# A change to a kernel

A Trainium2 kernel in raw Bass. Each change is traced through the code before it is run; then its result is given, and at the end why.

## The inputs

From the reference program:

~~~python
D_MODEL = 1024
BATCH = 1
SEQ = 1024
DEPTH = 2
CTX_LEN = 256
GRID_W = 64
HEAD_DIM = 64
GROUP_W = D_MODEL // 4
N_FOURIER_HEADS = GROUP_W // HEAD_DIM
N_Q_HEADS = GROUP_W // HEAD_DIM
N_KV_HEADS = 2
Q_PER_KV = N_Q_HEADS // N_KV_HEADS
KV_W = N_KV_HEADS * HEAD_DIM
WINDOW = 128
ATTN_BLOCK = 128
POOL_WINDOWS = (2, 4, 8, 16)
POOL_CH = GROUP_W // len(POOL_WINDOWS)
N_SGU_HEADS = 4
SGU_HEAD = GROUP_W // N_SGU_HEADS
SGU_CHUNK = 128
N_EXPERT_GROUPS = 4
EXPERTS_PER_GROUP = 8
N_EXPERTS = N_EXPERT_GROUPS * EXPERTS_PER_GROUP
TOP_K_FINE = 2
D_EXPERT = D_MODEL // 2
MOE_BLOCK = 128
ROPE_BASE = 10000.0
LN_EPS = 1e-6
NEG_INF = -1e30
RES_ALPHA = (2 * DEPTH) ** 0.25
INIT_BETA = (8 * DEPTH) ** -0.25
COL_FOURIER = 0
COL_Q = COL_FOURIER + GROUP_W
COL_K = COL_Q + N_Q_HEADS * HEAD_DIM
COL_V = COL_K + KV_W
COL_POOL = COL_V + KV_W
COL_U = COL_POOL + GROUP_W
COL_G = COL_U + GROUP_W
D_IN = COL_G + GROUP_W
kernel_name = 'hybrid_parallel_heads_flow_backbone'
def setup_inputs(seed: int = 0) -> dict:
    key = jax.random.key(seed)
    ks = jax.random.split(key, 24)
    f32 = jnp.float32
    L, D = DEPTH, D_MODEL
    def nrm(k, shape, fan_in, gain=1.0):
        return jax.random.normal(k, shape, f32) * (gain * fan_in ** -0.5)
    def std(k, shape, s=1.0):
        return jax.random.normal(k, shape, f32) * s
    return {
        'x': std(ks[0], (BATCH, SEQ, D)),
        'c': std(ks[1], (BATCH, D)),
        'ctx': std(ks[2], (BATCH, CTX_LEN, D)),
        'c_ctx': std(ks[3], (D,)),
        'w_ada': nrm(ks[4], (L, D, 6 * D), D, 0.5),
        'b_ada': std(ks[5], (L, 6 * D), 0.02),
        'w_in': nrm(ks[6], (L, D, D_IN), D),
        'w_fourier': nrm(ks[7], (L, GROUP_W, GROUP_W), GROUP_W),
        'attn_sink': std(ks[8], (L, N_Q_HEADS)),
        'w_pool': nrm(ks[9], (L, len(POOL_WINDOWS), POOL_CH, POOL_CH), POOL_CH),
        'pool_scale': 1.0 + std(ks[10], (L, GROUP_W), 0.1),
        'w_sgu': nrm(ks[11], (L, N_SGU_HEADS, SGU_CHUNK, SGU_CHUNK), SGU_CHUNK),
        'b_sgu': 1.0 + std(ks[12], (L, N_SGU_HEADS, SGU_CHUNK), 0.1),
        'w_out': nrm(ks[13], (L, D, D), D, INIT_BETA),
        'ln1_g': 1.0 + std(ks[14], (L, D), 0.1),
        'ln1_b': std(ks[15], (L, D), 0.02),
        'w_router_group': nrm(ks[16], (L, D, N_EXPERT_GROUPS), D),
        'w_router_expert': nrm(ks[17], (L, D, N_EXPERT_GROUPS, EXPERTS_PER_GROUP), D),
        'w_exp_gate': nrm(ks[18], (L, N_EXPERTS, D, D_EXPERT), D),
        'w_exp_up': nrm(ks[19], (L, N_EXPERTS, D, D_EXPERT), D),
        'w_exp_down': nrm(ks[20], (L, N_EXPERTS, D_EXPERT, D), D_EXPERT, INIT_BETA),
        'ln2_g': 1.0 + std(ks[21], (L, D), 0.1),
        'ln2_b': std(ks[22], (L, D), 0.02),
    }
def setup_inputs(seed=0):
    import zlib
    import numpy as np
    out = dict(_drawn_inputs(seed))
    spreads = {}
    factors = {'ctx': 8.0,
     'c_ctx': 4.513,
     'b_ada': 5.105,
     'attn_sink': 52.038,
     'pool_scale': 7.255,
     'b_sgu': 8.0}
    for name, (base, spread) in spreads.items():
        noise = np.random.default_rng([zlib.crc32(name.encode()), seed]).standard_normal(out[name].shape)
        drawn = base * np.exp(spread * noise) if base else spread * noise
        out[name] = jnp.asarray(drawn.astype(out[name].dtype))
    for name, factor in factors.items():
        out[name] = (out[name] * factor).astype(out[name].dtype)
    return out
~~~

## The kernel

This version passes the check below. Parts that the changes do not touch are left out, as marked.

~~~python
from contextlib import ExitStack
import numpy as np
import concourse.bass as bass
from concourse import mybir
F32 = mybir.dt.float32
I32 = mybir.dt.int32
BF16 = mybir.dt.bfloat16
ALU = mybir.AluOpType
ACT = mybir.ActivationFunctionType
AX = mybir.AxisListType.X
P = 128
HP = P // 2
# ... lines 13 to 25 left out
NG, EPG = 4, 8
NE = NG * EPG
NR = NG + NE
NTURNS = 28
# ... lines 30 to 33 left out
NEG = -1e30
# ... lines 35 to 37 left out
K_ID, K_TRI, K_ONE, K_ROT, K_CD, K_SD = (i * P for i in range(6))
# ... lines 39 to 42 left out
K_EW = K_GW + NG
K_IOTA = K_EW + EPG
# ... lines 45 to 50 left out
def constant_tables():
# ... lines 52 to 67 left out
    before = np.where(r[None, :] >= r[:, None], 0, NEG)
    after = np.where(r[None, :] <= r[:, None], 0, NEG)
# ... lines 70 to 102 left out
class Steps:
    def __init__(self, sem):
        self.sem, self.n, self.base = sem, 0, 0
    def up(self):
        self.n += 1
        return 1
    def at(self):
        return self.base + self.n
    def enter(self, i, per):
        self.base, self.start, self.per = i * per, self.n, per
    def leave(self, times):
        assert self.n - self.start == self.per, (self.n - self.start, self.per)
        self.base, self.n = 0, self.start + times * self.per
# ... lines 116 to 125 left out
def semaphores(nc, ctx, suffix):
# ... lines 127 to 131 left out
    def sem(name):
        taken.append(nc.alloc_semaphore(name + suffix))
        return taken[-1]
# ... lines 135 to 147 left out
def rows_stats(nc, v, s, src, r):
    nc.vector.memset(r.spare[:, :], 0.0)
    for j in range(src.shape[-1] // r.w):
        nc.vector.bn_stats(r.stats[:, j, :], src[:, j * r.w:(j + 1) * r.w]).then_inc(s.sem, s.up())
    v.wait_ge(s.sem, s.at())
# ... lines 153 to 158 left out
def combine(nc, v, s, g, t, ya, yb, g2, lng, lnb, r, used, dst):
# ... lines 160 to 162 left out
    nc.vector.tensor_tensor(ya, ya, g2, ALU.mult).then_inc(s.sem, s.up())
    v.wait_ge(s.sem, s.at())
    nc.vector.scalar_tensor_tensor(ya, x, ALPHA, ya, ALU.mult, ALU.add).then_inc(s.sem, s.up())
    v.wait_ge(s.sem, s.at())
    rows_stats(nc, v, s, ya, r)
    v.wait_ge(r.var_ready, t + 1)
    nc.vector.scalar_tensor_tensor(ya, ya, r.mv[:, 0:1], lng, ALU.subtract, ALU.mult).then_inc(s.sem, s.up())
    v.wait_ge(s.sem, s.at())
    v.wait_ge(r.rstd_ready, t + 1)
    return nc.vector.scalar_tensor_tensor(dst if dst is not None else x, ya, r.rstd[:, :], lnb, ALU.mult, ALU.add)
def take_wait(pool, waited):
    pool.nop().then_inc(waited, 1)
# ... lines 175 to 178 left out
def project_first(nc, g, m):
# ... lines 180 to 184 left out
    with ExitStack() as ctx:
        sb = lambda n, s, dt=F32: ctx.enter_context(nc.sbuf_tensor(f"{n}_{l}", s, dt))
        sem = semaphores(nc, ctx, f"_proj{l}")
# ... lines 188 to 209 left out
        with nc.Block() as block:
# ... lines 211 to 283 left out
            def _(v):
# ... lines 285 to 294 left out
                def sum_chunk(c):
                    if c > LEAD + 1:
                        v.wait_ge(added, (c - LEAD) // 2)
                    for h in range(PC):
                        n = PC * c + h
                        v.wait_ge(wa_in[n % NW], n // NW * 16 + 16)
                        for k in range(HK):
                            for i in range(2):
# ... lines 303 to 305 left out
                                else:
                                    v.wait_ge(s.sem, s.at() - 1)
                                    op = nc.vector.scalar_tensor_tensor(acc[:, i, :], w_k, by, acc[:, i, :], ALU.mult, ALU.add)
                                op.then_inc(s.sem, s.up())
                        v.wait_ge(s.sem, s.at())
# ... lines 311 to 336 left out
                for t in range(NT):
# ... lines 338 to 353 left out
                    rows_norm(nc, v, s, m.sg[:, t, :], m.sg[:, t, :], v_norm, t).then_inc(s.sem, s.up())
# ... lines 355 to 359 left out
            def _(act):
# ... lines 361 to 380 left out
                for t in range(NT):
# ... lines 382 to 386 left out
                    nc.scalar.activation(m.v[:, t + (2 if stream(t) else 1), :], B[:, GW:GW + P], ACT.Copy).then_inc(b_free, 1)
# ... lines 388 to 454 left out
def project_again(nc, g, m, l):
    a = g.a
    with ExitStack() as ctx:
        sb = lambda n, s, dt=F32: ctx.enter_context(nc.sbuf_tensor(f"{n}_{l}", s, dt))
        sem = semaphores(nc, ctx, f"_proj{l}")
# ... lines 460 to 483 left out
        with nc.Block() as block:
# ... lines 485 to 490 left out
                def step(t, q):
                    if not (t >= NT - 2):
                        sp.wait_ge(used, t + 1)
                        sp.wait_ge(turned, t + 1)
                        fetch(t + 2, q)
# ... lines 496 to 515 left out
                def step(t, q):
                    if not (t >= NT - 2):
                        norm_power(nc, pool, g, c_norm, t + 2)
                        norm_power(nc, pool, g, x_norm, t + 2)
                    if not kv_only(t):
                        norm_power(nc, pool, g, v_norm, t)
# ... lines 522 to 527 left out
            def _(v):
                s = Steps(v_step)
                def normalise(t, q):
# ... lines 531 to 535 left out
                    combine(nc, v, s, g, t, xn[q][:, :], yb[q][:, :], g2[:, stream(t), :], ln2[:, 0, :], ln2[:, 1, :],
                            c_norm, used, None).then_inc(s.sem, s.up())
                    v.wait_ge(s.sem, s.at())
# ... lines 539 to 546 left out
                def step(t, q):
                    last = t == NT - 1
                    if not last:
                        modulate(t + 1, 1 - q)
                    if not (t >= NT - 2):
                        normalise(t + 2, q)
                    v.wait_ge(c_done, t + 1)
                    kdst = (m.kT, P) if not stream(t) else (m.kcT, -LT * P)
                    pdst = PAD if not stream(t) else PL + PAD - LT * P
                    if kv_only(t):
                        nc.vector.tensor_copy(m.kcT[:, at_tile(t, P, -LT * P)], C[:, 2, :]).then_inc(c_free, 1)
                    else:
                        nc.vector.tensor_copy(m.qT[:, :, at_tile(t)], C[:, 0:2, :])
                        nc.vector.tensor_copy(kdst[0][:, at_tile(t, P, kdst[1])], C[:, 2, :])
                        nc.vector.tensor_copy(m.pT[:, 0, at_tile(t, P, pdst)], C[:, 3, :]).then_inc(c_free, 1)
                        v.wait_ge(d_done, t + 1)
                        nc.vector.tensor_copy(m.pT[:, 1, at_tile(t, P, pdst)], Dk[:, :]).then_inc(d_free, 1)
                        v.wait_ge(a_free, t + 2)
                        sg = m.sg[:, t, :]
                        rows_norm(nc, v, s, sg, sg, v_norm, t).then_inc(s.sem, s.up())
# ... lines 567 to 573 left out
            def _(act):
# ... lines 575 to 580 left out
                def gating(t, q):
                    act.wait_ge(landed[q], (t - q) * 16 + 32)
                    nc.scalar.activation(xn[q][:, :], xn[q][:, :], ACT.Copy, scale=g.gate[:, t, 0:1]).then_inc(gated, 1)
                def step(t, q):
                    if not kv_only(t):
                        act.wait_ge(a_done, t + 1)
                        nc.scalar.activation(m.u[:, :, at_tile(t)], A[:, 0:GW].rearrange("p (j n) -> p j n", j=2), ACT.Gelu)
                        nc.scalar.activation(m.sg[:, t, :], A[:, GW:2 * GW], ACT.Gelu).then_inc(a_free, 1)
                    act.wait_ge(b_done, t + 1)
                    vb = 1 if not stream(t) else 2
                    if not kv_only(t):
                        nc.scalar.activation(m.a[:, t, :], B[:, 0:GW], ACT.Copy)
                    nc.scalar.activation(m.v[:, t + vb, :], B[:, GW:GW + P], ACT.Copy).then_inc(b_free, 1)
                    if not (t == NT - 1):
                        modulate(t + 1, 1 - q)
                    if t + 2 < NT:
                        gating(t + 2, q)
# ... lines 598 to 614 left out
                def step(t, q):
                    pe.wait_ge(mod_a, t + 1)
                    pe.wait_ge(mod_v, t + 1)
                    h = hT[q]
                    if not kv_only(t):
                        pe.wait_ge(a_free, t + 1)
                        pe.wait_ge(ug_ld, 16)
                        for j in range(2):
                            run(A[:, j * P:(j + 1) * P], lambda k: w[:, k, C_U + j * P:C_U + (j + 1) * P], lambda k: h[:, k, :])
                        run(A[:, GW:2 * GW], lambda k: h[:, k, :], lambda k: w[:, k, C_U + GW:D_IN]).then_inc(a_done, 1)
                    pe.wait_ge(b_free, t + 1)
                    pe.wait_ge(w_ld, 32)
                    if not kv_only(t):
                        run(B[:, 0:GW], lambda k: h[:, k, :], lambda k: w[:, k, C_F:C_Q])
                    run(B[:, GW:GW + P], lambda k: h[:, k, :], lambda k: w[:, k, C_V:C_P]).then_inc(b_done, 1)
                    if not (t == NT - 1):
                        turn(t + 1, 1 - q)
                    pe.wait_ge(c_free, t + 1)
                    if not kv_only(t):
                        for j in range(2):
                            run(C[:, j, :], lambda k: w[:, k, C_Q + j * P:C_Q + (j + 1) * P], lambda k: h[:, k, :])
                    i = run(C[:, 2, :], lambda k: w[:, k, C_K:C_V], lambda k: h[:, k, :])
                    if not kv_only(t):
                        i = run(C[:, 3, :], lambda k: w[:, k, C_P:C_P + P], lambda k: h[:, k, :])
                    i.then_inc(c_done, 1)
                    if not kv_only(t):
                        pe.wait_ge(d_free, t + 1)
                        run(Dk[:, :], lambda k: w[:, k, C_P + P:C_U], lambda k: h[:, k, :]).then_inc(d_done, 1)
                turn(0, 0)
                tiles(step)
def transform(nc, g, m, l):
# ... lines 646 to 648 left out
    with ExitStack() as ctx:
        sb = lambda n, s, dt=F32: ctx.enter_context(nc.sbuf_tensor(f"{n}_{l}", s, dt))
        sem = semaphores(nc, ctx, f"_trans{l}")
# ... lines 652 to 681 left out
        with nc.Block() as block:
# ... lines 683 to 701 left out
            def _(v):
# ... lines 703 to 707 left out
                def two(o, x, y, op):
                    nc.vector.tensor_tensor(o, x, y, op).then_inc(s.sem, s.up())
# ... lines 710 to 713 left out
                v.wait_ge(s.sem, s.at())
# ... lines 715 to 720 left out
                v.wait_ge(s.sem, s.at())
                two(Z[0], T[8], T[9], ALU.add)
                two(Z[1], T[8], T[9], ALU.subtract)
                for o, x, c, y, op in ((Z[4], T[10], c8, T[1], ALU.add), (Z[5], T[11], -c8, T[3], ALU.subtract),
                                       (Z[6], T[10], -c8, T[1], ALU.add), (Z[7], T[11], -c8, T[3], ALU.add)):
                    nc.vector.scalar_tensor_tensor(o, x, c, y, ALU.mult, op).then_inc(s.sem, s.up())
                v.wait_ge(s.sem, s.at())
                if ctx_out:
                    nc.vector.tensor_tensor(zc[:, 1, :], m.a[:, LT, :], m.a[:, LT + 1, :], ALU.subtract).then_inc(z_done, 1)
# ... lines 730 to 737 left out
                def halves(o, x, lo, hi, sh, rows, t):
                    for base, n in streams:
                        b0, b1 = base - lo, base + n + hi
                        nc.vector.tensor_tensor(o[rows, t, b0:b1], x[rows, t, b0 - sh[0]:b1 - sh[0]], x[rows, t, b0 + sh[1]:b1 + sh[1]],
                                                ALU.add).then_inc(s.sem, s.up())
# ... lines 743 to 745 left out
                v.wait_ge(s.sem, s.at())
                halves(B, A, 6, 6, (1, 1), upper, 0)
                halves(B, A, 6, 6, (1, 1), every, 1)
                v.wait_ge(s.sem, s.at())
                halves(A, B, 4, 4, (2, 2), every, 1)
                v.wait_ge(s.sem, s.at())
                halves(B, A, 0, 0, (4, 4), upper, 1)
                v.wait_ge(s.sem, s.at())
# ... lines 754 to 757 left out
                for rows, src in ((low, A), (upper, B)):
                    for st, c0, e0 in ends:
                        nc.vector.tensor_tensor(edge[rows, st, :, e0:e0 + 8], src[rows, :, c0:c0 + 8],
                                                g.k[rows, K_EDGE:K_EDGE + 32].rearrange("p (t e) -> p t e", t=2)[:, :, e0:e0 + 8],
                                                ALU.mult).then_inc(s.sem, s.up())
                v.wait_ge(s.sem, s.at())
                for rows, src in ((low, A), (upper, B)):
                    for t in range(2):
                        for c0, n in streams:
                            nc.vector.scalar_tensor_tensor(A[rows, t, c0:c0 + n], src[rows, t, c0:c0 + n], g.k[rows, K_IW + t:K_IW + t + 1],
                                                           p[rows, t, c0:c0 + n], ALU.mult, ALU.subtract).then_inc(s.sem, s.up())
                v.wait_ge(s.sem, s.at())
                for n, (st, c0, e0) in enumerate(ends):
                    nc.vector.tensor_tensor(A[:, :, c0:c0 + 8], edge[:, st, :, e0:e0 + 8], p[:, :, c0:c0 + 8],
                                            ALU.subtract).then_inc(pooled, 1)
                v.wait_ge(rope_in, 16)
                for i, (t, n) in enumerate(RUNS):
                    v.wait_ge(rot_mm, i + 1)
                    if i:
                        v.wait_ge(s.sem, s.at())
# ... lines 778 to 782 left out
                    nc.vector.tensor_tensor(qk(t, n), qk(t, n), pb[:, 0, 0:512] if i % 2 else pb[:, 1, 0:512], ALU.add).then_inc(s.sem, s.up())
            @block.scalar
            def _(act):
                for i, (st, k1, h) in enumerate(jobs):
                    act.wait_ge(dft_mm, i + 1)
                    dst = X[:, h, :, k1:SEQ:R] if st == 0 else X[:, h, :, SEQ + k1:SEQ + CTX:RC]
                    nc.scalar.activation(dst, Dp[i % 4][:, 0:2 * P].rearrange("p (c n) -> p c n", c=2), ACT.Copy).then_inc(dft_out, 1)
                act.wait_ge(pool_in, 80)
                for i, (t, (c0, n)) in enumerate([(t, sp_) for t in range(2) for sp_ in spans]):
                    act.wait_ge(pl_mm, i + 1)
                    o = c0 + (PAD if c0 < SEQ else 3 * PAD)
                    nc.scalar.activation(m.pT[:, t, o:o + n], Dp[i % 4][:, 0:n], ACT.Copy, scale=psc[:, t:t + 1]).then_inc(pl_out, 1)
                for i, (h, (c0, n)) in enumerate([(h, sp_) for h in range(2) for sp_ in spans]):
                    act.wait_ge(four_mm, i + 1)
                    nc.scalar.activation(m.four[:, h, c0:c0 + n], M[i % 2][:, 0:n], ACT.Copy).then_inc(four_out, 1)
# ... lines 798 to 844 left out
def attend(nc, g, m, l):
    a = g.a
    N = NT if l < DEPTH - 1 else LT
    BW = 3 * P
    KW = BW + CTX
    with ExitStack() as ctx:
        sb = lambda n, s, dt=F32: ctx.enter_context(nc.sbuf_tensor(f"{n}_{l}", s, dt))
        sem = semaphores(nc, ctx, f"_att{l}")
# ... lines 853 to 890 left out
        turn_of, turns = {}, [0, 0]
# ... lines 892 to 901 left out
        with nc.Block() as block:
# ... lines 903 to 974 left out
            def _(v):
                s = Steps(v_step)
                small = lambda i: i.then_inc(s.sem, s.up())
                done = lambda: v.wait_ge(s.sem, s.at())
                def maxima(t, pair):
# ... lines 980 to 998 left out
                    nc.vector.tensor_tensor(sd[:, h], sink[:, h], mx2[:, :], ALU.subtract).then_inc(maxed, 1)
# ... lines 1000 to 1035 left out
                def norm1(u):
# ... lines 1037 to 1040 left out
                    if u < N - 1:
                        v.wait_ge(n1.rstd_ready, u + 1)
                        nc.vector.tensor_scalar(x, x, n1.mv[:, 0:1], n1.rstd[:, :], ALU.subtract, ALU.mult).then_inc(norm1_done, 1)
                    else:
                        v.wait_ge(n1.var_ready, N)
                        v.wait_ge(ln1_in, 32)
                        nc.vector.scalar_tensor_tensor(x, x, n1.mv[:, 0:1], ln1[:, 0, :], ALU.subtract, ALU.mult).then_inc(gained, 1)
# ... lines 1048 to 1050 left out
                def norm2(u):
# ... lines 1052 to 1056 left out
                    else:
# ... lines 1058 to 1060 left out
                        nc.vector.scalar_tensor_tensor(h, x, n2.mv[:, 0:1], vec[:, 2, :], ALU.subtract, ALU.mult).then_inc(scaled2, 1)
# ... lines 1062 to 1096 left out
            def _(act):
# ... lines 1098 to 1111 left out
                def copy_turned(t, pair):
# ... lines 1113 to 1115 left out
                    for j, group in enumerate(blocks(t)):
# ... lines 1117 to 1122 left out
                        nc.scalar.activation(dst, src, ACT.Copy).then_inc(T_read[b], 1)
                def logits(u):
                    b, n = turn_of["router", u, 0, 0]
                    act.wait_ge(T_full[b], n + 1)
                    nc.scalar.activation(g.logits[:, u, :], T[b][:, 1, 0:NR], ACT.Copy).then_inc(T_read[b], 1)
                for t in range(N + 2):
                    if t >= 3:
                        logits(t - 3)
                    if att(t):
# ... lines 1132 to 1135 left out
                        nc.scalar.activation(rb[:, :, :], O[:, 2:4, :], ACT.Copy).then_inc(rb_read, 1)
                    if t >= N:
                        for half in range(2) if t == N else (1,):
                            b, n = turn_of["h2", t - 2, half, 0]
                            act.wait_ge(T_full[b], n + 1)
                            nc.scalar.activation(hT[:, 4 * half:4 * half + 4, :], T[b][:, :, :], ACT.Copy).then_inc(T_read[b], 1)
                    if rtr(t):
# ... lines 1143 to 1146 left out
                        for o in (0, HD):
                            nc.scalar.activation(lt[o:o + NR, :], T[b][o:o + NR, 0, :], ACT.Copy).then_inc(lt_ready, 1)
# ... lines 1149 to 1271 left out
def route_and_experts(nc, g, l):
    a = g.a
    N = NT if l < DEPTH - 1 else LT
# ... lines 1275 to 1277 left out
    TC = NTURNS
    with ExitStack() as ctx:
        sb = lambda n, s, dt=F32: ctx.enter_context(nc.sbuf_tensor(f"{n}_{l}", s, dt))
        sem = semaphores(nc, ctx, f"_moe{l}")
# ... lines 1282 to 1284 left out
        gtie, goh = sb("group_tie", [P, N]), sb("group_hot", [P, N, NG])
        masked, sel = sb("masked", [P, N, NG, EPG]), sb("fine_logits", [P, N, EPG])
        top = [sb(f"fine_top{k}", [P, N]) for k in range(2)]
# ... lines 1288 to 1294 stand in the diff
        moved, ends_n = sb("longs_halved", [P, NE]), sb("part_end_new", [P, 2, NE])
        give, give_i = sb("to_halve", [P, 1]), sb("to_halve_i", [P, 1], I32)
        begin = sb("part_start", [P, 2, NE])
        half, turns, cmp_t = sb("half_parts", [P, 1]), sb("turns", [P, 1]), sb("turn_cmp", [P, TC])
        spare, gap, gap0 = sb("spare_long", [P, 1]), sb("late_gap", [P, 1]), sb("late_gap_base", [P, 1])
# ... lines 1300 to 1306 stand in the diff
        bits_i, bits_f = [sb(f"place_{n}", [P, 2, N], I32) for n in ("turn", "row")], [sb(f"place_{n}_f", [P, 2, N]) for n in ("turn", "row")]
        bits_s, second, second_i = sb("place_row_short", [P, 2, N]), sb("second_short", [P, 2, N]), sb("second_short_i", [P, 2, N], I32)
        names, digit_i, digit = sb("slot_names", [P, N, 2], I32), sb("slot_digit_i", [P, 2, N, 2], I32), sb("slot_digit", [P, 2, N, 2])
        name_hot = sb("name_hot", [P, N, 2, 2, TC], BF16)
        long_hot, short_hot = sb("long_hot", [P, N, 2, P], BF16), sb("short_hot", [P, N, 2, HP], BF16)
        room = [sb(f"room{i}", [P, (20 - 4 * i) * P]) for i in range(2)]
        picked = [room[0][:, k * 2 * N * NE:(k + 1) * 2 * N * NE].rearrange("p (a t e) -> p a t e", a=2, t=N) for k in range(2)]
        turn_hot = room[1][:, 0:N * 2 * TC].rearrange("p (t k n) -> p t k n", t=N, k=2)
        low, name_f, tok_f, name_i = sb("slot_low", [P, 2, TC]), sb("slot_name_f", [P, TC]), sb("slot_token_i", [P, TC], I32), sb("slot_name", [P, 2, TC], I32)
        tok = sb("slot_token", [P, 2, TC], I32)
        waited, taken, rows_seen = sem("waited"), sem("taken"), sem("rows_seen")
        wgu = [sb(f"w_gate_up{i}", [P, 2, KT, DE]) for i in range(2)]
        wd = [sb(f"w_down{i}", [P, JT, D]) for i in range(2)]
        idx, dst = [sb(f"rows_idx{i}", [P, 1], I32) for i in range(2)], [sb(f"y_idx{i}", [P, 1], I32) for i in range(2)]
# ... lines 1321 to 1330 left out
        Hs, Ts = psum("gate_up_short", [P, 2, 2 * P]), psum("hid_turned", [P, 4, P])
        flat = lambda x: x[:, :, :].rearrange("p a b -> p (a b)")
        before, total = flat(Hs)[:, 0:N * NE].rearrange("p (t e) -> p t e", t=N), flat(Ts)[:, 0:NE]
# ... lines 1334 to 1340 stand in the diff
        g_in, u_in, d_in = ([sem(f"{n}_in{i}") for i in range(2)] for n in ("gate", "up", "down"))
        copied, rows_in, rows_clear = sem("idx_copied"), [sem(f"rows_in{i}") for i in range(2)], sem("rows_clear")
        turned, xT_ready = [sem(f"rows_turned{i}") for i in range(2)], [sem(f"xT_ready{i}") for i in range(2)]
# ... lines 1344 to 1351 left out
        def each_turn(eng, body):
            eng.wait_ge(table_ready, 1)
            n = eng.value_load(tab[0:1, 4 * TC:4 * TC + 1], min_val=TURNS_MIN, max_val=TURNS_MAX)
# ... lines 1355 to 1357 left out
        with nc.Block() as block:
            @block.sync
            def _(sp):
                def weights(i):
                    for q in range(2):
                        e = sp.value_load(tab[0:1, bass.ds(i + q * TC, 1)], min_val=0, max_val=NE - 1)
                        new = sp.value_load(tab[0:1, bass.ds(i + (2 + q) * TC, 1)], min_val=0, max_val=1)
                        if q == 0:
                            sp.wait_ge(h_full, i * 4 + 4)
                        else:
                            sp.wait_ge(rows_in[0], i * 16 + 16)
                            take_wait(sp, rows_seen)
                            sp.wait_ge(hs_full, i + 1)
                        for o, (n, s) in enumerate((("w_exp_gate", g_in), ("w_exp_up", u_in))):
# ... lines 1372 to 1377 stand in the diff
                        src = a["w_exp_down"][l][bass.ds(e, 1)].rearrange("a (j p) n -> p (a j) n", p=P)
                        sp.dma_start(wd[q][:, :, :], src, cond=new).then_inc(d_in[q], 16)
                if last:
                    sp.dma_start(g2[:, :], g.mods[l, 0:1, 5 * D:6 * D].to_broadcast([P, D])).then_inc(g2_in, 16)
                    for h in range(2):
                        sp.dma_start(g2_s[h * HP:(h + 1) * HP, :], g.mods[l, 0:1, 5 * D + h * 512:5 * D + (h + 1) * 512].to_broadcast([HP, 512])).then_inc(g2_in, 16)
# ... lines 1384 to 1392 stand in the diff
                s = Steps(copied)
                def fetch(i, q):
                    rows = slice(0, P if q == 0 else HP)
                    nc.gpsimd.tensor_copy(idx[q][:, :], tok[:, q, bass.ds(i, 1)]).then_inc(s.sem, s.up())
                    pool.wait_ge(s.sem, s.at())
                    take_wait(pool, waited)
                    pool.indirect_dma_start(xg[q][rows, :], None, g.h2[:, :],
                                            bass.IndirectOffsetOnAxis(ap=idx[q][rows, 0:1], axis=0),
                                            bounds_check=NT * P - 1, oob_is_err=False).then_inc(rows_in[q], 16)
                def store(i, q):
                    nc.gpsimd.tensor_copy(dst[q][:, :], name_i[:, q, bass.ds(i, 1)]).then_inc(s.sem, s.up())
                    pool.wait_ge(s.sem, s.at())
                    pool.wait_ge((y_done, ys_done)[q], (i * 2 + 4, i + 2)[q])
                    take_wait(pool, waited)
# ... lines 1407 to 1430 left out
                pool.wait_ge(rows_in[0], n * 16 + 32)
                pool.wait_ge(rows_in[1], n * 16 + 16)
            @block.vector
            def _(v):
                s = Steps(v_step)
                step = lambda i: i.then_inc(s.sem, s.up())
                done = lambda: v.wait_ge(s.sem, s.at())
                tt, red, sts, ts = nc.vector.tensor_tensor, nc.vector.tensor_reduce, nc.vector.scalar_tensor_tensor, nc.vector.tensor_scalar
# ... lines 1439 to 1441 left out
                step(tt(gdiff[:, :, :], G, over(gtop[:, :], NG), ALU.subtract))
                done()
                nc.vector.engine_nop().then_inc(exp_in, 1)
                step(tt(goh[:, :, :], G, over(gtop[:, :], NG), ALU.is_equal))
# ... lines 1446 to 1473 left out
                tt(both[:, :, :], chosen[0], chosen[1], ALU.add).then_inc(hot_ready, 1)
# ... lines 1475 to 1499 left out
                for i in range(5):
                    sh, to = 1 << i, ends[i % 2]
                    step(nc.vector.tensor_copy(to[:, :, 0:sh], src[:, :, 0:sh]))
                    step(tt(to[:, :, sh:NE], src[:, :, sh:NE], src[:, :, 0:NE - sh], ALU.add))
                    done()
                    src = to
                step(tt(give[:, :], src[:, LONG, NE - 1:NE], src[:, SHORT, NE - 1:NE], ALU.subtract))
                done()
                step(ts(give_i[:, :], give[:, :], 0.0, 171.0, ALU.max, ALU.mult))
                done()
                step(ts(give_i[:, :], give_i[:, :], 9, None, ALU.arith_shift_right))
# ... lines 1511 to 1513 left out
                step(ts(moved[:, :], src[:, 2, :], give[:, 0:1], None, ALU.min))
                done()
                step(tt(ends_n[:, LONG, :], src[:, LONG, :], moved[:, :], ALU.subtract))
                step(sts(ends_n[:, SHORT, :], moved[:, :], 2.0, src[:, SHORT, :], ALU.mult, ALU.add))
                done()
                src = ends_n
                step(tt(half[:, :], src[:, SHORT, NE - 1:NE], src[:, LONG, NE - 1:NE], ALU.add))
                step(nc.vector.tensor_copy(begin[:, :, 1:NE], src[:, :, 0:NE - 1]))
                step(ts(gap0[:, :], src[:, LONG, NE - 1:NE], 2.0 * P, -float(P), ALU.mult, ALU.add))
                step(nc.vector.tensor_copy(line[:, 1, :], src[:, LONG, :]))
                done()
                step(sts(cmp_t[:, :], g.k[:, K_IOTA:K_IOTA + TC], 2.0, half[:, 0:1].to_broadcast([P, TC]), ALU.mult, ALU.is_lt))
                step(tt(parts[:, 0:2, :], src[:, :, :], begin[:, :, :], ALU.subtract))
                step(ts(lift0[:, :], begin[:, SHORT, :], 2.0 * P, float(P), ALU.mult, ALU.add))
                done()
                step(red(turns[:, :], cmp_t[:, :], AX, ALU.add))
                step(ts(limit[:, :], parts[:, LONG, :], float(P), None, ALU.mult))
                step(sts(lift0[:, :], src[:, LONG, :], -2.0 * P, lift0[:, :], ALU.mult, ALU.add))
                done()
                step(tt(turns[:, :], turns[:, :], src[:, LONG, NE - 1:NE], ALU.max))
# ... lines 1534 to 1536 left out
                step(sts(gap[:, :], turns[:, :], -2.0 * P, gap0[:, :], ALU.mult, ALU.add))
                step(sts(late[:, :], begin[:, SHORT, :], turns[:, 0:1], parts[:, SHORT, :], ALU.is_ge, ALU.mult))
                step(tt(spare[:, :], src[:, LONG, NE - 1:NE], turns[:, :], ALU.subtract))
                done()
                step(sts(lift[:, :], late[:, :], gap[:, 0:1], lift0[:, :], ALU.mult, ALU.add))
                step(ts(late_in[:, :], begin[:, SHORT, :], spare[:, 0:1], 1.0, ALU.add, ALU.add))
                step(tt(early[:, :], parts[:, SHORT, :], late[:, :], ALU.subtract))
                done()
                tt(line[:, 3, :], late_in[:, :], late[:, :], ALU.mult).then_inc(lines_ready, 1)
                tt(line[:, 4, :], begin[:, SHORT, :], early[:, :], ALU.add).then_inc(lines_ready, 1)
                v.wait_ge(prefixed, 1)
                step(tt(short[:, :, :], before, across(limit[:, :], N), ALU.is_ge))
                step(sts(val[:, :, :], across(begin[:, LONG, :], N), 2.0 * P, before, ALU.mult, ALU.add))
                done()
                step(tt(short[:, :, :], short[:, :, :], across(lift[:, :], N), ALU.mult))
                done()
                step(tt(val[:, :, :], val[:, :, :], short[:, :, :], ALU.add))
                for k in range(2):
                    step(tt(picked[k][:, 0, :, :], chosen[k], before, ALU.mult))
# ... lines 1556 to 1589 stand in the diff
                step(ts(second_i[:, :, :], bits_i[1][:, :, :], float(P + HP), None, ALU.is_ge))
                step(ts(second[:, :, :], bits_i[1][:, :, :], float(P + HP), None, ALU.is_ge))
                step(ts(bits_s[:, :, :], bits_i[1][:, :, :], -float(P), None, ALU.add))
                step(nc.vector.tensor_copy(bits_f[1][:, :, :], bits_i[1][:, :, :]))
# ... lines 1594 to 1623 stand in the diff
                v.wait_ge(slots_summed, 1)
                step(nc.vector.tensor_copy(low[:, 1, :], name_ps[1][:, 1, :]))
                done()
                step(tt(name_f[:, :], name_ps[1][:, 0, :], low[:, 1, :], ALU.add))
                done()
                step(ts(tok_f[:, :], name_f[:, :], NO_NAME, None, ALU.add))
                step(sts(name_i[:, 1, :], name_f[:, :], 2.0, g.k[:, K_UPPER:K_UPPER + 1].to_broadcast([P, TC]), ALU.mult, ALU.add))
                done()
                step(ts(tok[:, 1, :], tok_f[:, :], 1, None, ALU.arith_shift_right))
# ... lines 1633 to 1635 left out
                step(sts(name_i[:, 0, :], name_ps[0][:, 0, :], NO_NAME, low[:, 0, :], ALU.add, ALU.add))
                done()
                ts(tok[:, 0, :], name_i[:, 0, :], 1, None, ALU.arith_shift_right).then_inc(slots_ready, 1)
                v.wait_ge(exp_out, 2)
                step(red(gsum[:, :], gexp[:, :, :], AX, ALU.add))
                step(ts(esum[:, :], eexp[:, :], 1.0, None, ALU.add))
# ... lines 1642 to 1672 left out
                if last:
                    v.wait_ge(g2_in, 48)
                turn_copy(0, 0)
# ... lines 1676 to 1685 stand in the diff
                        nc.scalar.activation(silu[:, j % 2, :], H[j % 2][:, 0, :], ACT.Silu).then_inc(silu_done, 1)
                    if not last:
                        act.wait_ge(yo_free[0], i + 1)
                        for h in range(2):
                            act.wait_ge(y_full, i * 2 + h + 3)
                            nc.scalar.activation(yo[:, h * 512:(h + 1) * 512], Y[:, h, :], ACT.Copy).then_inc(y_done, 1)
# ... lines 1692 to 1694 left out
                    nc.scalar.activation(hidT_s[:, :, :], Ts[:, 0:2, :], ACT.Copy).then_inc(hidT_s_ready, 1)
                    if not last:
                        act.wait_ge(yo_free[1], i + 1)
                        act.wait_ge(ys_full, i + 2)
                        nc.scalar.activation(yo_s[:, :], Y[:, 0, :], ACT.Copy).then_inc(ys_done, 1)
                each_turn(act, outputs)
            @block.tensor
            def _(pe):
                pe.nop().then_inc(h_full, 4)
                pe.nop().then_inc(hs_full, 1)
                pe.nop().then_inc(y_full, 2)
                pe.nop().then_inc(ys_full, 1)
# ... lines 1707 to 1717 stand in the diff
                pe.wait_ge(lines_ready, 2)
# ... lines 1719 to 1725 stand in the diff
                pe.wait_ge(slots_hot, 3)
                both_k = [(t, k) for t in range(N) for k in range(2)]
                for n, (t, k) in enumerate(both_k):
# ... lines 1729 to 1738 left out
                def turn(i, q, ks):
                    if ks[0] == 0:
                        pe.wait_ge(rows_in[q], i * 16 + 16)
                        if q:
                            take_wait(pe, taken)
# ... lines 1744 to 1792 left out
def finish(nc, g):
    l = DEPTH - 1
    with ExitStack() as ctx:
        sb = lambda n, s, dt=F32: ctx.enter_context(nc.sbuf_tensor(f"{n}_end", s, dt))
        sem = semaphores(nc, ctx, "_end")
# ... lines 1798 to 1809 left out
        with nc.Block() as block:
# ... lines 1811 to 1838 left out
            def _(v):
                s = Steps(v_step)
                small = lambda i: i.then_inc(s.sem, s.up())
                done = lambda: v.wait_ge(s.sem, s.at())
# ... lines 1843 to 1850 left out
                def centre(t):
                    v.wait_ge(var_ready, t + 1)
                    nc.vector.scalar_tensor_tensor(ya[:, t, :], S[t % NS][:, :, :].rearrange("p a n -> p (a n)"), mv[:, t, 0:1], ln2[:, 0, :],
                                                   ALU.subtract, ALU.mult).then_inc(centred, 1)
# ... lines 1855 to 1882 left out
        def sb(name, shape, dt=F32):
            return ctx.enter_context(nc.sbuf_tensor(name, shape, dt))
# ... lines 1885 to 1943 left out
~~~

## The check

Each version is built for the chip and then run in the instruction-level simulator with its race detector on. The run must end, and the outputs must be finite and agree with the reference within bounds. A version can fail by a data race, a semaphore race, a deadlock, NaN or inf, wrong values, a read of memory that it has not written, or a refusal by the build. The simulator fills memory that was never written with NaN and refuses most reads of bytes that still belong to an earlier tile.

## Change 1, to the kernel above

~~~diff
--- before.py
+++ after.py
@@ -1288,7 +1288,8 @@
         tie, eoh = sb("fine_tie", [P, N]), [sb(f"fine_hot{k}", [P, N, EPG]) for k in range(2)]
         ediff, eexp, esum = sb("fine_diff", [P, N]), sb("fine_exp", [P, N]), sb("fine_sum", [P, N])
         hot = [sb(f"expert_hot{k}", [P, N, NG, EPG]) for k in range(2)]
-        both = sb("expert_both", [P, N, NE])
+        both, count_w = sb("expert_both", [P, N, NE], BF16), sb("count_weights", [P, 2, P], BF16)
+        count_w_set = sem("count_weights_set")
         count_i = sb("expert_tokens", [P, 2, NE], I32)
         parts = sb("expert_parts", [P, 3, NE])
         ends = [sb(f"part_end{i}", [P, 3, NE]) for i in range(2)]
@@ -1300,7 +1301,7 @@
         late, lift0, lift, limit = sb("late", [P, NE]), sb("short_lift_base", [P, NE]), sb("short_lift", [P, NE]), sb("long_tokens", [P, NE])
         line, col = sb("lines", [P, 5, NE]), sb("line_col", [NE, 5])
         late_in, early, per_e = sb("late_in", [P, NE]), sb("early", [P, NE]), sb("turn_of_expert", [NE, 2, TC])
-        tab_f, tab = sb("table_f", [1, 4 * TC + 1]), sb("table", [1, 4 * TC + 1], I32)
+        tab_f, tab = sb("table_f", [1, 4 * TC]), sb("table", [1, 4 * TC + 1], I32)
         val, short = sb("place_all", [P, N, NE]), sb("is_short", [P, N, NE])
         ranks = sb("ranks", [P, 2, 2, N])
         rank_i, place_i = sb("rank_i", [P, 2, N], I32), sb("place_i", [P, 2, N], I32)
@@ -1334,7 +1335,8 @@
         col_ps = flat(Ts)[0:NE, 2 * P:2 * P + 5]
         tab_ps, name_ps = H[1][0:1, :, 0:TC], [b[:, 0:2 * TC].rearrange("p (i t) -> p i t", i=2) for b in (flat(H[0]), Y[:, 0, :])]
         v_step, exp_in, exp_out, hot_ready, counted, prefixed = sem("v_step"), sem("exp_in"), sem("exp_out"), sem("hot_ready"), sem("counted"), sem("prefixed")
-        lines_ready, lines_turned = sem("lines_ready"), sem("lines_turned")
+        lines_ready, lines_turned, col_ready, table_rows = sem("lines_ready"), sem("lines_turned"), sem("line_col_ready"), sem("table_rows")
+        within, changed, tab_step = sb("turn_within", [NE, 3, TC]), sb("turn_changed", [1, 2, TC]), sem("table_step")
         per_e_ready, turns_listed = sem("per_e_ready"), sem("turns_listed")
         table_ready, slots_hot, slots_summed, slots_ready = (
             sem(n) for n in ("table_ready", "slots_hot", "slots_summed", "slots_ready"))
@@ -1372,6 +1374,8 @@
                             src = a[n][l][bass.ds(e, 1)].rearrange("a (p k) n -> p (a k) n", k=KT)
                             sp.dma_start(wgu[q][:, o, :, :], src, cond=new).then_inc(s[q], 16)
                         if q == 0:
+                            sp.wait_ge(rows_in[0], i * 16 + 16)
+                            take_wait(sp, rows_seen)
                             sp.wait_ge(y_full, i * 2 + 2)
                         else:
                             sp.wait_ge(ys_full, i + 1)
@@ -1384,9 +1388,41 @@
                 each_turn(sp, weights)
             @block.gpsimd
             def _(pool):
+                def list_turns():
+                    iota0, iota1 = (g.k[0:NE, K_IOTA + j:K_IOTA + j + TC] for j in range(2))
+                    n = Steps(tab_step)
+                    step = lambda i: i.then_inc(n.sem, n.up())
+                    done = lambda: pool.wait_ge(n.sem, n.at())
+                    ts, tt = nc.gpsimd.tensor_scalar, nc.gpsimd.tensor_tensor
+                    pool.wait_ge(col_ready, 1)
+                    step(ts(per_e[:, 0, :], iota0, col[:, 0:1], None, ALU.is_ge))
+                    step(ts(within[:, 0, :], iota0, col[:, 1:2], None, ALU.is_lt))
+                    step(ts(per_e[:, 1, :], iota0, col[:, 2:3], None, ALU.is_ge))
+                    step(ts(within[:, 1, :], iota0, col[:, 4:5], None, ALU.is_lt))
+                    step(ts(within[:, 2, :], iota1, col[:, 3:4], None, ALU.is_equal))
+                    done()
+                    step(tt(per_e[:, :, :], per_e[:, :, :], within[:, 0:2, :], ALU.mult))
+                    done()
+                    tt(per_e[:, 0, :], per_e[:, 0, :], within[:, 2, :], ALU.add).then_inc(per_e_ready, 1)
+                    pool.wait_ge(table_rows, 1)
+                    t_of = tab_f[:, 0:2 * TC].rearrange("p (q t) -> p q t", q=2)
+                    f_of = tab_f[:, 2 * TC:4 * TC].rearrange("p (q t) -> p q t", q=2)
+                    tab_q = tab[:, 0:4 * TC].rearrange("p (q t) -> p q t", q=4)
+                    step(tt(changed[:, :, 1:TC], t_of[:, :, 1:TC], t_of[:, :, 0:TC - 1], ALU.subtract))
+                    step(nc.gpsimd.tensor_copy(tab_q[:, 0:2, :], t_of))
+                    step(nc.gpsimd.tensor_copy(tab[:, 4 * TC:4 * TC + 1], turns[0:1, :]))
+                    done()
+                    step(ts(changed[:, :, 1:TC], changed[:, :, 1:TC], 0.0, -1.0, ALU.is_equal, ALU.mult))
+                    done()
+                    step(ts(changed[:, :, 1:TC], changed[:, :, 1:TC], 1.0, None, ALU.add))
+                    done()
+                    step(tt(f_of[:, :, 1:TC], changed[:, :, 1:TC], f_of[:, :, 1:TC], ALU.mult))
+                    done()
+                    nc.gpsimd.tensor_copy(tab_q[:, 2:4, :], f_of).then_inc(table_ready, 1)
                 for q in range(2):
                     nc.gpsimd.memset(xg[q][:, :], 0.0).then_inc(rows_clear, 1)
                 pool.wait_ge(rows_clear, 2)
+                list_turns()
                 pool.wait_ge(slots_ready, 1)
                 for q in range(2):
                     nc.gpsimd.nop().then_inc(yo_free[q], 1)
@@ -1556,34 +1592,17 @@
                 done()
                 for k in range(2):
                     step(tt(picked[k][:, 1, :, :], chosen[k], val[:, :, :], ALU.mult))
-                v.wait_ge(lines_turned, 1)
-                step(nc.vector.tensor_copy(col[:, :], col_ps))
                 done()
                 for k in range(2):
                     step(red(ranks[:, k, :, :], picked[k][:, :, :, :], AX, ALU.add))
-                placed = s.at()
-                iota0, iota1 = (g.k[0:NE, K_IOTA + j:K_IOTA + j + TC] for j in range(2))
-                step(ts(per_e[:, 0, :], iota0, col[:, 0:1], None, ALU.is_ge))
-                step(ts(per_e[:, 1, :], iota0, col[:, 2:3], None, ALU.is_ge))
-                listed = s.at()
-                v.wait_ge(s.sem, placed)
+                done()
                 step(nc.vector.tensor_copy(rank_i[:, :, :], ranks[:, :, 0, :]))
                 step(tt(place_i[:, :, :], ranks[:, :, 0, :], ranks[:, :, 1, :], ALU.add))
-                placed = s.at()
-                v.wait_ge(s.sem, listed)
-                step(sts(per_e[:, 0, :], iota0, col[:, 1:2], per_e[:, 0, :], ALU.is_lt, ALU.mult))
-                listed = s.at()
-                sts(per_e[:, 1, :], iota0, col[:, 4:5], per_e[:, 1, :], ALU.is_lt, ALU.mult).then_inc(per_e_ready, 1)
-                v.wait_ge(s.sem, placed)
+                done()
                 step(ts(rank_i[:, :, :], rank_i[:, :, :], P - 1, None, ALU.bitwise_and))
-                placed = s.at()
-                v.wait_ge(s.sem, listed)
-                sts(per_e[:, 0, :], iota1, col[:, 3:4], per_e[:, 0, :], ALU.is_equal, ALU.add).then_inc(per_e_ready, 1)
-                v.wait_ge(s.sem, placed)
+                done()
                 step(tt(place_i[:, :, :], place_i[:, :, :], rank_i[:, :, :], ALU.subtract))
-                placed = s.at()
-                step(nc.vector.tensor_copy(tab_f[:, 4 * TC:4 * TC + 1], turns[0:1, :]))
-                v.wait_ge(s.sem, placed)
+                done()
                 step(ts(bits_i[0][:, :, :], place_i[:, :, :], 8, None, ALU.arith_shift_right))
                 step(ts(bits_i[1][:, :, :], place_i[:, :, :], 2 * P - 1, None, ALU.bitwise_and))
                 done()
@@ -1594,30 +1613,15 @@
                 done()
                 step(tt(bits_f[0][:, :, :], bits_i[0][:, :, :], second_i[:, :, :], ALU.add))
                 step(sts(bits_s[:, :, :], second[:, :, :], -float(HP), bits_s[:, :, :], ALU.mult, ALU.add))
-                placed = s.at()
-                v.wait_ge(turns_listed, 1)
-                t_of = tab_f[:, 0:2 * TC].rearrange("p (q t) -> p q t", q=2)
-                f_of = tab_f[:, 2 * TC:4 * TC].rearrange("p (q t) -> p q t", q=2)
-                step(nc.vector.tensor_copy(t_of, tab_ps[:, 0:2, :]))
-                step(nc.vector.tensor_copy(f_of[:, :, 0:1], tab_ps[:, 2:4, 0:1]))
-                listed = s.at()
-                v.wait_ge(s.sem, placed)
+                done()
                 wide = lambda x, n: over(x[:, :, :].rearrange("p k t -> p t k"), n)
                 iota = lambda c, n: g.k[:, c:c + n].unsqueeze(1).unsqueeze(1).to_broadcast([P, N, 2, n])
                 step(tt(turn_hot[:, :, :, :], iota(K_IOTA, TC), wide(bits_f[0], TC), ALU.is_equal))
                 placed = s.at()
-                v.wait_ge(s.sem, listed)
-                step(tt(f_of[:, :, 1:TC], t_of[:, :, 1:TC], t_of[:, :, 0:TC - 1], ALU.not_equal))
-                listed = s.at()
                 tt(short_hot[:, :, :, :], iota(K_IOTA, HP), wide(bits_s, HP), ALU.is_equal).then_inc(slots_hot, 1)
-                v.wait_ge(s.sem, listed)
-                step(tt(f_of[:, :, 1:TC], f_of[:, :, 1:TC], tab_ps[:, 2:4, 1:TC], ALU.mult))
-                listed = s.at()
                 v.wait_ge(s.sem, placed)
                 for i in range(2):
                     tt(name_hot[:, :, :, i, :], turn_hot[:, :, :, :], over(digit[:, i, :, :], TC), ALU.mult).then_inc(slots_hot, 1)
-                v.wait_ge(s.sem, listed)
-                nc.vector.tensor_copy(tab[:, :], tab_f[:, :]).then_inc(table_ready, 1)
                 for h in range(2):
                     t = slice(h * (N // 2), (h + 1) * (N // 2))
                     tt(long_hot[:, t, :, :], iota(K_IOTA, P)[:, t, :, :], wide(bits_f[1], P)[:, t, :, :], ALU.is_equal).then_inc(slots_hot, 1)
@@ -1676,10 +1680,15 @@
                 each_turn(v, products)
             @block.scalar
             def _(act):
+                nc.scalar.activation(count_w[:, :, :], g.k[:, K_TRI:K_TRI + 2 * P].rearrange("p (a n) -> p a n", a=2), ACT.Copy).then_inc(count_w_set, 1)
                 act.wait_ge(exp_in, 1)
                 nc.scalar.activation(gexp[:, :, :], gdiff[:, :, :], ACT.Exp).then_inc(exp_out, 1)
                 act.wait_ge(exp_in, 2)
                 nc.scalar.activation(eexp[:, :], ediff[:, :], ACT.Exp).then_inc(exp_out, 1)
+                act.wait_ge(lines_turned, 1)
+                nc.scalar.activation(col[:, :], col_ps, ACT.Copy).then_inc(col_ready, 1)
+                act.wait_ge(turns_listed, 1)
+                nc.scalar.activation(tab_f[:, 0:4 * TC].rearrange("p (q t) -> p q t", q=4), tab_ps, ACT.Copy).then_inc(table_rows, 1)
                 def outputs(i):
                     for j in range(JT):
                         act.wait_ge(h_full, i * 4 + j + 5)
@@ -1707,11 +1716,12 @@
                 pe.nop().then_inc(y_done, 2)
                 pe.nop().then_inc(ys_done, 1)
                 pe.wait_ge(hot_ready, 1)
-                ones = g.k[:, K_ONE:K_ONE + P]
+                ones = count_w[:, 1, :]
+                pe.wait_ge(count_w_set, 1)
                 for t in range(N):
                     mm = nc.tensor.matmul(total, ones, both[:, t, :], start=t == 0, stop=t == N - 1)
                 mm.then_inc(counted, 1)
-                nc.tensor.matmul(before, g.k[:, K_TRI:K_TRI + P], both[:, :, :], start=True, stop=False)
+                nc.tensor.matmul(before, count_w[:, 0, :], both[:, :, :], start=True, stop=False)
                 for u in range(N - 1):
                     mm = nc.tensor.matmul(before[:, u + 1:N, :], ones, across(both[:, u, :], N - 1 - u), start=False, stop=u == N - 2)
                 mm.then_inc(prefixed, 1)
@@ -1719,7 +1729,7 @@
                 for j in range(5):
                     mm = nc.tensor.matmul(col_ps[:, j:j + 1], line[:, j, :], g.k[:, K_ID:K_ID + 1], start=True, stop=True)
                 mm.then_inc(lines_turned, 1)
-                pe.wait_ge(per_e_ready, 2)
+                pe.wait_ge(per_e_ready, 1)
                 for j, c in enumerate((K_PART, K_ONE)):
                     mm = nc.tensor.matmul(tab_ps[:, 2 * j:2 * j + 2, :], g.k[0:NE, c:c + 1], per_e[:, :, :], start=True, stop=True)
                 mm.then_inc(turns_listed, 1)
~~~

### Trace

1. The diff in order.
 - `both` becomes BF16. `count_w` [P,2,P] BF16 and `count_w_set` are new.
 - `tab_f` loses its last column.
 - `col_ready`, `table_rows`, `tab_step`, `within` [NE,3,TC] and `changed` [1,2,TC] are new.
 - SP gains, for q == 0, a wait on `rows_in[0]` and a nop that raises `rows_seen`.
 - Pool gains `list_turns()`: it writes `per_e`, `within`, `changed`, part of `tab_f`, and `tab`.
 - Vector loses the copy of `col_ps`, the `per_e` work, the reads of `tab_ps`, `tab` and the `table_ready` increment; `placed`/`listed` become `done()`.
 - Scalar fills `count_w`, `col` (from bank Ts) and `tab_f` (from bank H[1]).
 - PE counts with BF16 operands and waits for `per_e_ready` 1 instead of 2.

2. Space and dtype. `both` at N=10 falls from 1280 to 640 B per partition. `count_w` adds 512, `within` 336 and `changed` 224, while `tab_f` drops 4, so growth is about 428 B. `both` holds `chosen[0] + chosen[1]`, a sum of 0/1 hots, exact in BF16. It is an elementwise `tensor_tensor`, not an accumulation, and both operands of each counting matmul are now BF16. Sums land in fp32 PSUM, as the Trainium skill's PSUM page says of a matmul on this chip.

3. Does `count_w` hold the right blocks? `K_ID, K_TRI, K_ONE` are 0, 128, 256. `g.k[:, K_TRI:K_TRI + 2 * P]` as a=2 gives TRI in row 0 and ONE in row 1. PE reads `count_w[:, 0, :]` for `before` and `count_w[:, 1, :]` as `ones`. Scalar raises `count_w_set` on the copy itself, and `pe.wait_ge(count_w_set, 1)` precedes the first matmul. Later uses of `ones` in left-out PE lines are not visible. The printed ones are `total` and `before[:, u + 1:N, :]`, both with `both`.

4. The `col` path. PE writes `col_ps` (bank Ts, 32 partitions, 5 columns) after `lines_ready` 2 and raises `lines_turned`. Scalar waits for it, copies, and raises `col_ready`. Could another engine touch Ts meanwhile? PE's next matmuls stand behind `per_e_ready`, which needs `col_ready`. Vector's read of `total`, also in Ts, feeds the counts, hence the part ends and `line`. Its consumers come before `lines_ready`, so by data dependence that read is over. Vector is then reading `before`, in Hs, another bank.

5. Pool's `per_e`. Five compares write `per_e[:,0]`, `within[:,0]`, `per_e[:,1]`, `within[:,1]` and `within[:,2]`, so `tab_step` reaches 5; `done()` waits for 5. The product over [32,2,28] gives (iota>=c0)(iota<c1) and (iota>=c2)(iota<c4), and the next `done()` waits for 6. The last add puts (iota1==c3) on row 0 and raises `per_e_ready` to 1. These are the old expressions. Row 1 finished before that add was issued, so one increment covers both rows and PE's threshold of 1 matches. Every operand is in SBUF, which matters since GpSimd cannot reach PSUM; `col` and `tab_f` are exactly the SBUF copies.

6. The table. PE writes `tab_ps` in H[1] as rows 0:2 and 2:4, giving [1,4,28]. Scalar copies it to 112 columns of `tab_f` and raises `table_rows`. Pool forms the difference over columns 1..27 (step 7), copies rows 0:2 (8) and the turn count (9), then waits for 9. Equal neighbours give 1·(-1) = -1, then +1 gives 0; different ones give 0, then 1. That matches the old `not_equal`. The multiply reads `f_of[:, :, 1:TC]`; column 0 stays as Scalar wrote it. `changed` column 0 is never written, and no slice reads it. The last copy fills columns 56..111, and column 112 came from `turns`. All 113 entries are complete at `table_ready`: the earlier ones by `done()`, the last by its own increment. Each dependent Pool pair has a wait between.

7. Is `turns[0:1, :]` ordered for Pool, which has no direct wait on Vector? Vector writes `turns`, passes `done()` before `line` is formed, raises `lines_ready`, then PE raises `lines_turned`, Scalar `col_ready`, and Pool waits for that. The chain is complete. No printed Vector line rewrites `turns` later.

8. Vector dropped `v.wait_ge(turns_listed, 1)`. Did that guard a bank? H[1] is next written by the expert matmuls. They stand behind `each_turn`'s `table_ready`, or at a prologue behind `rows_in`, whose fetches Pool issues only after `list_turns()`. Scalar's H[1] read is therefore over. Name sums go to H[0] and Y, other banks.

9. The simplified Vector chain. Each of `ranks`, `rank_i`/`place_i`, the mask, the subtraction, and `bits_f`/`bits_s` is followed by `done()` before its reader. `placed = s.at()` now follows `turn_hot`, and `v.wait_ge(s.sem, placed)` precedes the `name_hot` products. `slots_hot` still gets short_hot plus two, matching PE's 3.

10. Can the new order deadlock? Scalar waits `exp_in` 2 before `lines_turned`. The second increment is in left-out lines; Vector needs `exp_out` 2 after `slots_ready`, and no line between the printed slot steps raises it. It cannot depend on `table_ready`, since Vector waits for nothing from Pool before then. Only a place after `slots_summed` would close a cycle. The printed lines there show none, though three are left out; `ediff` belongs to the early top-two work, so this remains a small doubt. Otherwise the chain is Vector lines, PE, Scalar, Pool, PE, Scalar, Pool, without a loop.

11. SP's new wait. At i=0 it needs `rows_in[0]` 16, raised by the fetch of turn 0 after `slots_ready`. At i=5 it needs 96, and at the last trip n·16. It now blocks `wd[0]` of turn i. Does fetch i need that weight? No: rows i are an input of turn i's down product, and anything they wait for belongs to earlier turns, whose weights SP issued in earlier trips. The same threshold is waited for in q == 1 of the same trip, so no new value is introduced. Does doubling `rows_seen` upset a waiter? No printed line waits on it. It has the same form as `waited`, raised several times per turn on Pool; Pool's left-out loop lines could not be checked.

12. Weighing. No fault was found. The riskiest new access is Pool's read of `turns` without a direct wait on the original writer; `pool.wait_ge(col_ready, 1)` closes it. The residual risk lies in left-out uses of `rows_seen`, `ones` and `exp_in`. The forecast is that the version will pass.

Verdict before the run: it passes the check (chance of passing: 85 in 100).

### Result

The version passed the check. It also gave the right result on a Trainium2 chip.

## Why change 1 passed

A near version was refused by the build:

~~~text
AssertionError: tensor_tensor on nc.gpsimd: not_equal with in0 dt.float32, in1 dt.float32 and out dt.float32 has no Pool-engine datapath: with a floating-point out the Pool engine runs only pow, or add, subtract and mult on floating-point inputs (neuron-cc: NCC_IBIR766 "the Pool engine only supports pow/add/subtract/mult for float TensorTensor", or NCC_IXCG966 / NCC_IXCG083 when in0 is a 32- or 64-bit integer); use nc.vector.tensor_tensor
  line 1920, in build: route_and_experts(nc, g, l)
  line 1389, in route_and_experts: @block.gpsimd
  line 1420, in _: list_turns()
  line 1411, in list_turns: step(tt(changed[:, :, 1:TC], t_of[:, :, 1:TC], t_of[:, :, 0:TC - 1], ALU.not_equal))
~~~

From that version to this one:

~~~diff
--- before.py
+++ after.py
@@ -1409,10 +1409,15 @@
                     f_of = tab_f[:, 2 * TC:4 * TC].rearrange("p (q t) -> p q t", q=2)
                     tab_q = tab[:, 0:4 * TC].rearrange("p (q t) -> p q t", q=4)
-                    step(tt(changed[:, :, 1:TC], t_of[:, :, 1:TC], t_of[:, :, 0:TC - 1], ALU.not_equal))
+                    step(tt(changed[:, :, 1:TC], t_of[:, :, 1:TC], t_of[:, :, 0:TC - 1], ALU.subtract))
                     step(nc.gpsimd.tensor_copy(tab_q[:, 0:2, :], t_of))
                     step(nc.gpsimd.tensor_copy(tab[:, 4 * TC:4 * TC + 1], turns[0:1, :]))
-                    step(nc.gpsimd.tensor_copy(tab_q[:, 2:4, 0:1], f_of[:, :, 0:1]))
-                    done()
-                    tt(tab_q[:, 2:4, 1:TC], changed[:, :, 1:TC], f_of[:, :, 1:TC], ALU.mult).then_inc(table_ready, 1)
+                    done()
+                    step(ts(changed[:, :, 1:TC], changed[:, :, 1:TC], 0.0, -1.0, ALU.is_equal, ALU.mult))
+                    done()
+                    step(ts(changed[:, :, 1:TC], changed[:, :, 1:TC], 1.0, None, ALU.add))
+                    done()
+                    step(tt(f_of[:, :, 1:TC], changed[:, :, 1:TC], f_of[:, :, 1:TC], ALU.mult))
+                    done()
+                    nc.gpsimd.tensor_copy(tab_q[:, 2:4, :], f_of).then_inc(table_ready, 1)
                 for q in range(2):
                     nc.gpsimd.memset(xg[q][:, :], 0.0).then_inc(rows_clear, 1)
~~~

The easiest place to break was the move of the table work from Vector to Pool. The old Vector line compared neighbouring experts with `ALU.not_equal` in a `tensor_tensor`. The near version kept that operator on `nc.gpsimd`, with float32 inputs and output, and the build refused it. By the message, with a floating-point out, Pool's `tensor_tensor` runs only pow, or add, subtract and mult on floating-point inputs. The rule comes from the message.

This version writes `ALU.subtract` on `t_of[:, :, 1:TC]` and `t_of[:, :, 0:TC - 1]`. It then tests the difference with `ts(..., 0.0, -1.0, ALU.is_equal, ALU.mult)` and adds 1.0. Equal neighbours give -1, then 0; different ones give 0, then 1, so the flag is the old one. The comparison now sits in a `tensor_scalar`, which this build accepted. The remaining `tt` operators are mult, add and subtract.

A `done()` stands between each dependent pair, and the last copy into `tab_q[:, 2:4, :]` raises `table_ready` itself. Scalar carries the PSUM results to `col` and `tab_f`, because GpSimd cannot touch PSUM, as the skill's PSUM page states.

The trace in hindsight. The forecast was right, but the trace never tested whether Pool may run each operator. Step 5 checks only that "Every operand is in SBUF", and step 6 proves that the value "matches the old `not_equal`" without asking why the form changed; the message supplies that.

Step 7 has false words: "passes `done()` before `line` is formed". `line[:, 1, :]` is written before `turns`; it is rows 3 and 4, which raise `lines_ready` to 2, that come after, so the chain still holds.

Recounted and right: 428 B, `tab_step` 5, 6 and 9, 113 entries, 96 at i=5.

Steps 3, 10 and 11 lean on left-out lines. The pass settles the deadlock doubt of step 10 and the `rows_seen` doubt of step 11 for this run.

To carry over. When elementwise work moves from Vector to Pool, check each `tensor_tensor` operator against its dtypes as well as its memory: with a floating-point out, the build's message allows only pow, or add, subtract and mult on floating-point inputs.
